# A change to a kernel

A Trainium2 kernel in Tile. Each change is traced through the code before it is run; then its result is given, and at the end why.

## The inputs

From the reference program:

~~~python
D_MODEL = 1024
BATCH = 1
SEQ = 1024
DEPTH = 1
NSA_HEADS = 8
NSA_KV_HEADS = 2
NSA_HEAD_DIM = 64
NSA_GROUP = NSA_HEADS // NSA_KV_HEADS
NSA_WIDTH = NSA_HEADS * NSA_HEAD_DIM
CMP_BLOCK = 32
CMP_STRIDE = 16
SLC_BLOCK = 64
SLC_TOPK = 16
WINDOW = 512
Q_BLOCK = 128
FORCE_SCORE = 1e4
NEG_INF = -1e30
RWKV_HEADS = 8
RWKV_HEAD_DIM = 64
RWKV_WIDTH = RWKV_HEADS * RWKV_HEAD_DIM
DECAY_RANK = 64
ICLR_RANK = 64
VRES_RANK = 32
GATE_RANK = 128
LNX_EPS = 1e-5 * RWKV_HEAD_DIM
D_FF = 2816
CONV_WIDTH = 3
EPS = 1e-6
NSA_Q_COLS = NSA_WIDTH
NSA_KV_COLS = NSA_KV_HEADS * NSA_HEAD_DIM
NSA_GATE_COLS = NSA_HEADS * 3
RWKV_SPLITS = (RWKV_WIDTH, RWKV_WIDTH, RWKV_WIDTH, DECAY_RANK, ICLR_RANK, GATE_RANK)
RWKV_COLS = sum(RWKV_SPLITS)
MERGE_COLS = 2 * D_MODEL
IN_SPLITS = (NSA_Q_COLS, NSA_KV_COLS, NSA_KV_COLS, NSA_KV_COLS, NSA_KV_COLS, NSA_KV_COLS, NSA_KV_COLS, NSA_GATE_COLS, RWKV_COLS, MERGE_COLS)
IN_COLS = sum(IN_SPLITS)
kernel_name = 'nsa_rwkv7_gated_hybrid'
~~~

The reference program's inputs, by name, type and shape:

~~~text
x: float32 [1, 1024, 1024]
norm_mix: float32 [1, 1024]
norm_ffn: float32 [1, 1024]
w_in: float32 [1, 1024, 5144]
qk_gain: float32 [1, 4, 64]
cmp_pe: float32 [1, 2, 32, 64]
cmp_w1: float32 [1, 2, 32, 64, 64]
cmp_w2: float32 [1, 2, 64, 64]
rwkv_mu: float32 [1, 1792]
rwkv_w0: float32 [1, 512]
rwkv_w_up: float32 [1, 64, 512]
rwkv_a0: float32 [1, 512]
rwkv_a_up: float32 [1, 64, 512]
rwkv_g_up: float32 [1, 128, 512]
rwkv_k_k: float32 [1, 512]
rwkv_k_a: float32 [1, 512]
rwkv_r_k: float32 [1, 8, 64]
rwkv_ln_w: float32 [1, 512]
rwkv_ln_b: float32 [1, 512]
vres_v0: float32 [0, 512]
vres_v1: float32 [0, 512, 32]
vres_v2: float32 [0, 32, 512]
proj_nsa: float32 [1, 512, 1024]
proj_rwkv: float32 [1, 512, 1024]
w_out: float32 [1, 1024, 1024]
ffn_up: float32 [1, 1024, 5632]
ffn_conv: float32 [1, 3, 5632]
ffn_down: float32 [1, 2816, 1024]
~~~

## The kernel

This version passes the check below. Parts that the changes do not touch are left out, as marked.

~~~python
from contextlib import ExitStack
import numpy as np
import concourse.bass as bass
import concourse.tile as tile
from concourse import mybir
F32 = mybir.dt.float32
FR = mybir.dt.float32r
F16 = mybir.dt.float16
BF = mybir.dt.bfloat16
AF = mybir.ActivationFunctionType
ALU = mybir.AluOpType
AX = mybir.AxisListType
PSUM = bass.MemoryType.PSUM
DRAM = bass.MemoryType.DRAM
S = 1024
# ... lines 16 to 22 left out
HF = 1
# ... lines 24 to 28 left out
LB = dict(zk=2, lw=2)
KB = dict(AR=3, GRB=3, X=2, UV=3, BK=2, GA=2, bonus=3)
SOLV = 1
ENG = dict(kk="V", kh="G", ka="G", e1="G", t1="V", c3="V", b1="V", b0="V", yc="V", uv="V", wt="A", tz="G", w1="A", w2="A")
WTAG = "B"
FST = None
RBANK = {"P": [0, 1]}
PF1, PF2, UW, BOFF = 10000, 10000, 300, 500
SOLP = ()
LAG = 1
NMF = 8
NLE = 4
PHM = 3
PHA = ()
NZS = 3
KY = (0, 1, 0, 0, 0)
OTAG = "A"
RTAG = "M"
VPA = 3
VPB = 1
VAT = (0, 0, 1)
# ... lines 50 to 56 stand in the diff
KT = 5
GAPS = (1, 1, 3)
SVP = 20000
SVI = 1
NE = 6
WV = (3, 99, 1)
WK = (0, 200)
LV = 20
NEW = 4
TSTEPS = [(0, 0), (0, 1), (1, 1), (2, 2), (2, 3), (3, 3)]
PFD = 5
DSEQ = "nnsnsnsn"
GD = 6
# ... lines 70 to 76 stand in the diff
XT = ("hhi_6", "hlo_5", "hlo_6", "hlo_7")
HT = ("hhi_4", "hlo_4", "hhi_5", "hhi_0", "hhi_7", "hlo_0", "hhi_1", "hlo_1", "hhi_2", "hlo_2", "hhi_3", "hlo_3", "g2h",
      "g2l", "g3h", "g3l")
WS = 256.0
WI = 1.0 / WS
CW = -0.5 * float(np.exp(-0.5))
LN2 = 0.6931471805599453
PAR = {}
_n = 0
for _k, _c in (("norm_mix", 8), ("norm_ffn", 8), ("gain", 4), ("mu", 14), ("w0", 4), ("a0", 4), ("k_k", 4),
# ... lines 87 to 97 left out
NMB = CST["gm"][0]
# ... lines 99 to 156 left out
def build(tc, D, dbg=None, upto=99):
    nc = tc.nc
    V, A, G, T = nc.vector, nc.scalar, nc.gpsimd, nc.tensor
    dbg = dbg or {}
    def load(t, src):
        return nc.sync.dma_start(t, src)
    with ExitStack() as ctx:
        def pool(name, bufs=1, space=None, stack=ctx, **kw):
            if space is not None:
                kw["space"] = space
            return stack.enter_context(tc.tile_pool(name=name, bufs=bufs, reuse_waits="tile", **kw))
        cp = pool("cst")
        pall = pool("ps", 1, PSUM).tile([128, 4096], F32, name="pall")
        wp = pool("w")
# ... lines 171 to 176 left out
        mus = cp.tile([128, PAR["mu"][1]], F32, name="mus")
        def P(name, j=0):
            o = PAR[name][0]
            return par[:, o + j:o + j + 1]
# ... lines 181 to 187 left out
        G.memset(epst[:, 1:2], LNX_EPS)
        identh = cp.tile([128, 128], F16, name="identh")
        V.tensor_copy(identh, ident)
        identm = cp.tile([128, 128], F16, name="identm")
        V.tensor_scalar(identm, ident, 60000.0, None, op0=ALU.mult)
        banks = {"P": [0, 1], "M": [2, 3], "A": [4, 5], "B": [6, 7]}
        def ps(tag):
# ... lines 195 to 207 stand in the diff
                pst = ExitStack()
                prep = pool("pre", 1, stack=pst, side="right")
        H = [slice(0, 512), slice(512, 1024)]
        def rstd_of(h, pss, rstd):
            A.activation(rstd[:, H[h]], pss, AF.Ln, bias=epst[:, 0:1], scale=1.0 / 1024)
            A.activation(rstd[:, H[h]], rstd[:, H[h]], AF.Exp, scale=-0.5)
        tanh = [None]
        def logexp(ins=None):
            if tanh[0] is not None:
                with tc.issue_after(ins or tanh[0]):
                    A.preload_act_table_set("natural_log_exp_and_others")
# ... lines 219 to 230 stand in the diff
            t_ = pool_ or wp
            n = nk if pool_ else 8
            hi = t_.tile([128, n, 128], F16, name="whi", bufs=2)
            lo = t_.tile([128, n, 128], F16, name="wlo", bufs=2)
            raw = t_.tile([128, n, 128], F32, name="wraw", bufs=2)[:, :nk]
            lastw[0] = load(raw, src).ins
            A.activation(hi[:, :nk], raw, AF.Copy, scale=WS)
            wk[0] += 1
            V.scalar_tensor_tensor(lo[:, :nk], raw, WS, hi[:, :nk], op0=ALU.mult, op1=ALU.subtract)
            return hi, lo
        lastm = [None]
        def mm3(ps, whi, wlo, xhi, xlo, nk, first=0):
            n = 0
            early = [(k, a, b) for k in range(first) for a, b in ((whi, xhi), (whi, xlo), (wlo, xhi))]
            for k, a, b in early + [(k, whi, b) for k in range(first, nk) for b in (xhi, xlo)] + [
                    (k, wlo, xhi) for k in range(first, nk)]:
                lastm[0] = T.matmul(ps, a[:, k], ks_(b, k), start=(n == 0), stop=(n == 3 * nk - 1)).ins
# ... lines 248 to 268 left out
        def run(g):
            if g is not None:
                for _ in g:
                    pass
        def passes(src, xhi, xlo, nk, evac, halves=(0, 1), tag="P"):
            hi, lo = src if isinstance(src, tuple) else wload(src, nk)
# ... lines 275 to 278 left out
        def project(*a, **kw):
            run(passes(*a, **kw))
# ... lines 281 to 283 left out
        z_d = dr.tile([14, 128, S], F32, name="z_d")
# ... lines 285 to 297 left out
        pd = cp.tile([128, 30], F32, name="pd")
# ... lines 299 to 304 left out
        V.tensor_scalar(pd[:, 26:30], par[:, o:o + 4], -0.5, 1.0, op0=ALU.mult, op1=ALU.add)
        o = PAR["mu"][0]
        V.tensor_scalar(mus, par[:, o:o + 14], WI, None, op0=ALU.mult)
        V.tensor_scalar(pd[:, 0:14], pd[:, 0:14], WI, None, op0=ALU.mult)
        for q_ in ("gain", "conv"):
            o, n_ = PAR[q_]
            V.tensor_scalar(par[:, o:o + n_], par[:, o:o + n_], WI, None, op0=ALU.mult)
        ast = ExitStack()
        ap_ = pool("att", 1, stack=ast, side="right")
        cb = ap_.tile([128, NMB - 256], F16, name="cb")
        def C(name):
            o, n = CST[name]
            return cb[:, o - 256:o - 256 + n]
        Vs = ap_.tile([128, 8, 2, 130], F16, name="Vs")
        Vw = ap_.tile([128, 8, 2, 130], F16, name="Vw")
        Vc = ap_.tile([128, 1, 2, 130], F16, name="Vc")
        G.memset(Vs[:, :, :, 64:65], 1.0)
        G.memset(Vw[:, :, :, 64:65], 1.0)
# ... lines 323 to 345 stand in the diff
            t_ = {"s": ("t1", "cum"), "r": ("e2", "BK"), "n": ("km", "kk")}[x][kr[0] % 2]
            return prep.tile([128, 512], F32, name="k" + x, tag=t_, bufs=1)
        def qtile(x):
            return AQ["p"].tile([128, 512], F32, name="q" + x, tag={"s": "nsq", "n": "nsq", "r": "nrs"}[x], bufs=2)
        def rms64(px, n, gcol, out, mk):
            sq = mk("s")
            logexp(A.activation(sq[:, :n], px, AF.Square, scale=WI).ins)
            pss = ps(RTAG)
            T.matmul(pss[:, :n], blk, sq[:, :n], start=True, stop=True)
            rs = mk("r")
            A.activation(rs[:, :n], pss[:, :n], AF.Ln, bias=epst[:, 0:1], scale=1.0 / 64)
            A.activation(rs[:, :n], rs[:, :n], AF.Exp, scale=-0.5)
            V.scalar_tensor_tensor(out, px, gcol, rs[:, :n], op0=ALU.mult, op1=ALU.mult)
        WT = D["w_t"]
        kst1, kst2 = {}, {}
        for nm, n in (("s", S), ("w", S), ("c", 128)):
            for g in range(2):
                kst1[nm, g] = ap_.tile([128, n], F16, name=f"k1{nm}{g}")
                kst2[nm, g] = ap_.tile([128, n], F16, name=f"k2{nm}{g}")
        def kstack(nm, br, kh, kl):
            n = kh.shape[1]
            so = PAR["sel"][0] + br
            for g in range(2):
                own = slice(64 * g, 64 * g + 64)
                oth = slice(64 - 64 * g, 128 - 64 * g)
                nc.sync.dma_start(kst1[nm, g][own], kh[own])
# ... lines 372 to 378 stand in the diff
            n_ = NMB - 256
            for i in range(4):
                w_ = min(512, n_ - 512 * i)
                load(cl4[i][:, :w_], D["cst"][:, 256 + 512 * i:256 + 512 * i + w_])
                G.tensor_scalar(cb[:, 512 * i:512 * i + w_], cl4[i][:, :w_], 6.0e-26, 0.0, op0=ALU.mult, op1=ALU.add)
            z = tmp.tile([128, 2240], F32, name="zp", tag="wnl")
            zp = [z[:, 528 * g:528 * g + 528].rearrange("p (l n) -> p l n", n=66) for g in range(2)]
            cw1 = [[prep.tile([128, 8, 64], F32, name=f"cw1{kv}{j}", tag=t_) for j, t_ in enumerate(tg_)]
                   for kv, tg_ in enumerate((("zk", "lw"), ("zr", "al")))]
            cw2 = tmp.tile([128, 2, 128], F32, name="cw2")
            pe = tmp.tile([128, 2, 16], F32, name="pe")
            load(pe, D["pe"])
            G.memset(cw2, 0.0)
            for g in range(2):
                for kv in range(2):
                    load(cw2[64 * g:64 * g + 64, kv, 64 * g:64 * g + 64], D["cw2"][kv])
            V.tensor_scalar(cw2[:, 0], cw2[:, 0], WS, None, op0=ALU.mult)
            for kv in range(2):
# ... lines 397 to 401 left out
            for kv in range(2):
# ... lines 403 to 405 left out
                def ev(h, pj):
                    for g in range(2):
                        for r in range(2):
                            dst = zp[g][64 * r:64 * r + 64, :, 1 + 32 * h:33 + 32 * h]
                            src = pj[64 * g:64 * g + 64].rearrange("p (n l r) -> p l n r", l=8, r=2)[:, :, :, r]
                            if r == g:
                                A.activation(dst, src, AF.Copy, scale=WI)
                            else:
                                V.tensor_scalar(dst, src, WI, None, op0=ALU.mult)
                project(W01[kv], hhi, hlo, 8, ev, tag="PB"[kv])
                yield KY[kv]
                ph = ps("A")
                for l in range(16):
                    j, c = divmod(l, 8)
                    for g in range(2):
                        T.matmul(ph[64 * g:64 * g + 64, j:j + 64], cw1[kv][j][:, c], zp[g][:, c, 2 * j:2 * j + 64],
                                 start=(l == 0), stop=(l == 15), skip_group_check=True)
                cb_ = tmp.tile([128, 1], F32, name="cvb", bufs=2)
                A.activation(cb_, ph[:, 0:1], AF.Copy)
                V.tensor_add(cb_, cb_, ph[:, 64:65])
                hid = tmp.tile([128, 63], F32, name="hid", bufs=2)
                V.tensor_scalar(hid, ph[:, 1:64], cb_, None, op0=ALU.add)
                th = tmp.tile([128, 63], F32, name="th")
                A.activation(th, hid, AF.Exp, scale=-1.0)
                V.tensor_scalar(th, th, 1.0, None, op0=ALU.add)
# ... lines 431 to 436 stand in the diff
                    pk = ps(PKT[0])
                    T.matmul(pk[:, 0:63], cw2[:, 0], hid, start=True, stop=True)
                    rms64(pk[:, 0:63], 63, P("gain", 1), kcn[:, 0:63], ktile)
                    kch = tmp.tile([128, 128], F16, name="kch")
                    kcl = tmp.tile([128, 128], F16, name="kcl")
                    V.tensor_copy(kch, kcn)
                    V.tensor_sub(kcl, kcn, kch)
                    kstack("c", 2, kch, kcl)
                else:
                    pv = ps(PKT[1])
                    T.matmul(pv[0:63, 0:128], hid, cw2[:, 1], start=True, stop=True)
# ... lines 448 to 466 stand in the diff
            load(wn, D["w_n"])
            wnh = tmp.tile([128, 8, 280], F16, name="wnh", tag="wnh")
            wnl = tmp.tile([128, 8, 280], F16, name="wnl", tag="wnl")
            G.tensor_scalar(wn, wn, WS, 0.0, op0=ALU.mult, op1=ALU.add)
            A.activation(wnh, wn, AF.Copy)
            G.tensor_sub(wnl, wn, wnh)
            for t in range(8):
                pn = ps("A")
                tk = slice(t % 4 * 128, t % 4 * 128 + 128)
                n = 0
                for k in range(8):
                    with tc.issue_after(pms[min(VPA * t + VPB, len(pms) - 1)]) if k == 0 and VPA else ExitStack():
                        for a, b in ((hhi, wnh), (hlo, wnh), (hhi, wnl)):
                            T.matmul(pn[:, 0:280], a[t // 4][k][:, tk], b[:, k], start=(n == 0), stop=(n == 23))
                            n += 1
                for j, vt in ((0, Vs), (1, Vw)):
                    src = pn[:, 128 * j:128 * j + 128].rearrange("p (g d) -> p g d", g=2)
                    A.activation(vt[:, t, :, 0:64], src, AF.Copy, scale=WI)
                    V.scalar_tensor_tensor(vt[:, t, :, 65:129], src, WI, vt[:, t, :, 0:64], op0=ALU.mult,
                                           op1=ALU.subtract)
                A.activation(gat[:, t], pn[:, 256:280], AF.Exp, scale=-WI)
            V.tensor_scalar(gat, gat, 1.0, None, op0=ALU.add)
        Mt = []
        qpair = {}
        mark = {}
        def qproj(i, tag="P", mk=None):
            mk = mk or qtile
            qh = AQ["q"].tile([128, S], F16, name="qh", bufs=2)
            ql = AQ["q"].tile([128, S], F16, name="ql", bufs=2)
            def ev(h, pj):
                qn = mk("n")
                rms64(pj, 512, P("gain", 0), qn, mk)
                if 'qn' in dbg:
                    nc.sync.dma_start(dbg['qn'][i][:, H[h]], qn)
                A.activation(qh[:, H[h]], qn, AF.Copy)
                V.tensor_sub(ql[:, H[h]], qn, qh[:, H[h]])
# ... lines 503 to 509 stand in the diff
                Mt.append(m)
            kst = ExitStack()
            AQ["k"] = pool("ktmp", 1, stack=kst, side="right")
            yield from kphase()
            yield KY[4]
            for i in range(4):
                qh, ql = qpair.pop(i)
                for g in range(2):
                    head = 4 * g + i
                    own = slice(64 * g, 64 * g + 64)
                    oth = slice(64 - 64 * g, 128 - 64 * g)
                    qd = AQ["q"].tile([128, S], F16, name="qd", bufs=3)
                    q2 = AQ["q"].tile([128, S], F16, name="q2", bufs=3)
# ... lines 523 to 529 stand in the diff
                    for br, nm in ((0, "s"), (1, "w")):
                        for t in range(8):
                            lo_ = 0 if br == 0 else max(0, t - 4)
                            nb = t + 1 - lo_
                            tk = slice(t * 128, t * 128 + 128)
                            for x, b0 in enumerate(range(0, nb, 4)):
                                b1 = min(nb, b0 + 4)
                                extra = []
                                if b1 == nb:
                                    extra.append((nb - 1, "md"))
                                if br == 1 and t >= 4 and b0 == 0:
                                    extra.append((0, "me"))
                                pm = ps("M")
                                pmi = T.matmul(pm[:, 0:(b1 - b0) * 128], qd[:, tk],
                                         kst1[nm, g][:, (lo_ + b0) * 128:(lo_ + b1) * 128],
                                         start=True, stop=not extra)
                                pms.append(pmi.ins)
                                for j, (b, mk) in enumerate(extra):
                                    T.matmul(pm[:, (b - b0) * 128:(b - b0) * 128 + 128], identm, C(mk),
                                             start=False, stop=(j == len(extra) - 1))
                                V.reduce_max(mp[:, x, br, t:t + 1], pm[:, 0:(b1 - b0) * 128], axis=AX.X)
                        if (i, g, br) == VAT:
                            vnat()
# ... lines 553 to 559 stand in the diff
                        T.matmul(pm[:, t * 64:t * 64 + 64], qd[:, t * 128:t * 128 + 128], kst1["c", g][:, 0:64],
                                 start=(t == 0), stop=False, skip_group_check=True)
                    T.matmul(pm, identm, C("mc"), start=False, stop=True, skip_group_check=True)
                    V.reduce_max(mp[:, 0, 2, :], pm.rearrange("p (t n) -> p t n", n=64), axis=AX.X)
                    mx = AQ["q"].tile([128, 3, 8], F32, name="mx", bufs=2)
                    V.tensor_max(mx, mp[:, 0], mp[:, 1])
                    V.tensor_scalar(mx, mx, -4.0e6, -1.0 / 64, op0=ALU.max, op1=ALU.mult)
                    M = Mt[(2 * i + g) % 2]
# ... lines 568 to 570 left out
                    for h in range(2):
                        pm = ps("M")
                        for t in range(4):
                            T.matmul(pm[:, t * 128:t * 128 + 128], M[:, 4 * h + t], identh, start=(t == 0),
                                     stop=(t == 3), skip_group_check=True)
                        A.activation(q2[oth, H[h]], pm[oth], AF.Copy)
                    if g == 0:
                        onat = AQ["p"].tile([128, 8, 128], F32, name="onat", bufs=2)
                    for br, nm in ((0, "s"), (1, "w"), (2, "c")):
                        vt = (Vs, Vw, Vc)[br]
                        nkey = 128
                        for h in range(2):
# ... lines 583 to 586 left out
                            for kb in kbs:
# ... lines 588 to 590 left out
                                b0 = 4 * h
# ... lines 592 to 601 left out
                                pa = ps("A")
                                ins = T.matmul(pa[0:nkey, rg], kst1[nm, g][:, ks], qd[:, tg], start=True, stop=False)
# ... lines 604 to 624 left out
                            gi = (head * 3) + (1, 2, 0)[br]
                            V.scalar_tensor_tensor(cf, pov[:, :, 64], 1e-30, gat[:, 4 * h:4 * h + 4, gi],
# ... lines 627 to 630 left out
                            if br == 0:
                                V.tensor_tensor(dst, pov[:, :, 0:64], cbr, op=ALU.mult)
                            else:
                                ot = AQ["p"].tile([128, 4, 64], F32, name="ot", bufs=2)
                                V.tensor_tensor(ot, pov[:, :, 0:64], cbr, op=ALU.mult)
                                G.tensor_add(dst, dst, ot)
                            yield (0.6, 0.6, 0.15)[br]
                for h in range(2):
                    pt = ps(OTAG)
                    for t in range(4):
                        T.transpose(pt[:, t * 128:t * 128 + 128], onat[:, 4 * h + t], ident)
                    oT = AQ["p"].tile([128, 512], F32, name="oT", bufs=1)
                    A.activation(oT, pt, AF.Copy)
# ... lines 644 to 649 stand in the diff
                z = FP["f"].tile([128, 512], F32, name="zs", bufs=NZS)
                A.activation(z, pj, AF.Copy, scale=pd[:, gi:gi + 1])
                V.scalar_tensor_tensor(z[:, 1:512], pj[:, 0:511], mus[:, gi:gi + 1], z[:, 1:512],
                                       op0=ALU.mult, op1=ALU.add)
                if h == 0:
                    A.activation(last, pj[:, 511:512], AF.Copy)
                else:
                    V.scalar_tensor_tensor(z[:, 0:1], last, mus[:, gi:gi + 1], z[:, 0:1], op0=ALU.mult, op1=ALU.add)
                nc.sync.dma_start(z_d[gi][:, H[h]], z)
            yield from passes(WT[8 + gi], hhi, hlo, 8, ev)
        def mproj(m, halves):
            def ev(h, pj):
                sg = FP["f"].tile([128, 512], F32, name="zs", bufs=NZS)
                tanh[0] = A.activation(sg, pj, AF.Tanh, scale=0.5 * WI).ins
                nc.sync.dma_start(sg_d[m][:, H[h]], sg)
            yield from passes(WT[22 + m], hhi, hlo, 8, ev, halves)
# ... lines 666 to 672 left out
        def reload(src):
            hi, lo = ktiles(FP["h"], "hhi"), ktiles(FP["h"], "hlo")
# ... lines 675 to 694 left out
                pj = {m: ps("P") for m in ms}
# ... lines 696 to 701 left out
        def oprep():
            ob["hi"] = [FP["h"].tile([128, 512], F16, name=f"ohi{k}", tag=f"hhi_{k}") for k in range(4)]
            ob["lo"] = [FP["h"].tile([128, 512], F16, name=f"olo{k}", tag=f"hlo_{k}") for k in range(4)]
# ... lines 705 to 712 left out
                V.tensor_sub(ob["lo"][k], t, ob["hi"][k])
            for _ in range(GAPS[1]):
                yield "gap"
        def gated(ms, h, hi, lo, s1, yt, pool_=None):
# ... lines 717 to 720 left out
                pj.append(ps("PB"[h]))
# ... lines 722 to 727 left out
        YS = (("fu", "fu"), ("hhi_4", "fu"), ("hhi_5", "yx"), ("hhi_0", "hlo_0"), ("hhi_1", "hlo_1"),
              ("hhi_2", "hlo_2"), ("hhi_3", "hlo_3"), ("hhi_7", "hlo_4"))
        def ysplit(m):
# ... lines 731 to 733 left out
            hi, lo = (half(t, n) for t, n in zip(YS[m], ("yh", "yl")))
# ... lines 735 to 739 left out
            yield from gated(ms, 0, ob["hi"], ob["lo"], [FP["f"].tile([128, 512], F32, name="zs", bufs=NZS) for _ in ms],
                             [ob["y"][m] for m in ms])
# ... lines 742 to 744 left out
        def yprep():
            for m in range(YE, 8):
                ysplit(m)
            ob["sq"] = FP["f"].tile([128, 512], F32, name="sq0", tag="sq0")
        def wout0(m):
            hi, lo = wload(D["w_out"][m], 8)
            xr = FP["h"].tile([128, 512], F32, name=f"xr{m}", tag=XT[m % 4])
            load(xr, D["xT"][m][:, H[0]])
            pj = ps("P")
# ... lines 754 to 760 left out
            else:
                sq = FP["f"].tile([128, 512], F32, name="zs", bufs=NZS)
                ob["sqi"] = A.activation(sq, xr, AF.Square).ins
                if m < 7:
                    G.tensor_add(ob["sq"], ob["sq"], sq)
                ob["sq7"] = sq
        h2g = [None] * 8
        def norm0():
            pss = ps("P")
# ... lines 770 to 775 left out
            hi, lo, los = [None] * 8, [None] * 8, []
            for n, k in enumerate(NK):
                hi[k], lo[k] = (FP["g" if n > 5 else "h"].tile([128, 512], F16, name=f"h2{c}0_{k}", tag=HT[2 * n + x])
# ... lines 779 to 785 left out
                src = t
# ... lines 787 to 796 left out
        def ffn0(i, tags="PP", gate=None, evac=None):
            uv, us, ws, pjs = [], [], [], []
            for o in range(2):
                us.append(FP["f"].tile([128, 512], F32, name="fu", bufs=3))
# ... lines 801 to 833 left out
        def prelude(j, h):
# ... lines 835 to 860 left out
            E("kh").tensor_mul(km, km, zk)
            E("t1").tensor_mul(zr, zr, km)
            nc.sync.dma_start(rk_d[j][:, H[h]], zr)
            BK = prep.tile([128, 4, 4, 64], F32, name="BK", bufs=1)
            E("b1").tensor_tensor(BK[:, :, 1:3, :], c2(km), c2(cum), op=ALU.mult)
            yield
            logexp()
            pk = ps("P")
# ... lines 869 to 876 left out
            E("b0").tensor_tensor(BK[:, :, 0:4:3, :], c2(al), c2(cum), op=ALU.mult)
            nc.sync.dma_start(units(bk_d)[:, :, j].rearrange("n p q s -> p n q s"), BK)
            yield
            pn = [ps("P"), ps("P")]
# ... lines 881 to 895 left out
        def loraproj():
# ... lines 897 to 904 left out
            whi = [pt("lhi0", "t1"), pt("lhi1", "cum"), FP["f"].tile([128, 512], FR, name="lhi2", tag="yx")]
            wlo, wlg = pt("llo", "zk"), pt("llg", "lw")
# ... lines 907 to 913 left out
            for h in range(2):
                if h:
                    xw = prep.tile([128, 2, 512], FR, name="lxw", tag="BK", bufs=1)
                    xs_ = [xw[:, 0], xw[:, 1], pt("lxg", "e2")]
                else:
                    xs_ = [pt("lx0", "zr"), pt("lx1", "al"), pt("lx2", "km")]
# ... lines 920 to 938 left out
                for j in range(4):
                    jc = slice(j * 128, j * 128 + 128)
                    for q in range(3):
                        pj, x = ps("P"), xs_[q]
# ... lines 943 to 952 left out
                        else:
                            o_ = 14 + 4 * q + j
                            tanh[0] = A.activation(t, pj, AF.Tanh, scale=0.5, bias=pd[:, o_:o_ + 1]).ins
                            c_ = (CW, 0.5)[q]
                            if q == 1:
                                t2 = FP["f"].tile([128, 512], F32, name="zs", bufs=NZS)
                                G.tensor_scalar(t2, t, pd[:, 22 + j:23 + j], pd[:, 26 + j:27 + j], op0=ALU.mult,
                                                op1=ALU.add)
                                nc.sync.dma_start(km_d[j][:, H[h]], t2)
                            G.tensor_scalar(t, t, c_, c_, op0=ALU.mult, op1=ALU.add)
                        nc.sync.dma_start((lw_d, al_d, gt_d)[q][j][:, H[h]], t)
                    if j in LY:
                        yield
            logexp()
        def step(gen):
            next(gen, None)
# ... lines 969 to 975 stand in the diff
                fillers += [(step, g_), rest.pop(0), (step, g_), rest.pop(0), (step, g_)]
        fillers += rest
        def stream(gen, start):
            p = start
            while True:
                old = tc.cur_priority
                tc.cur_priority = p
                w = next(gen, None)
                p = tc.cur_priority
                tc.cur_priority = old
# ... lines 986 to 989 left out
        def after():
            pass
        def fill1():
# ... lines 993 to 1000 left out
            fprio[0] = tc.cur_priority if FST is None or not fprio[1:] else fprio[0] + FST
            tc.cur_priority = old
# ... lines 1003 to 1009 left out
        p0 = tc.cur_priority
        fprio[0] = p0 + PF1
        weave(stream(attention(), p0), RATE1)
        while fillers:
            fill1()
        tc.cur_priority = p0 + 30000
        fillers += [(mproj, m_, (1,)) for m_ in range(NMF, 16)] + [(nsaprep,)] + [
            (nproj, 0, 1)] + [(nproj, m) for m in range(2, 8)] + [(oprep,), (rproj, 0, 1)] + [
                (rproj, m) for m in range(2, 8)] + [
# ... lines 1019 to 1024 stand in the diff
        banks["C"] = banks["B"]
        rst = ExitStack()
        rp = pool("rw", 1, stack=rst, side="right")
        hst[0].close()
        FP["g"] = pool("g0", 1, stack=hst[1])
        rl = pool("rl", 1, stack=rst)
        gmk = rp.tile([128, 192], F32, name="gmk")
        load(gmk, D["cst"][:, CST["gm"][0]:CST["gm"][0] + 192])
# ... lines 1033 to 1038 left out
        for j in range(4):
            G.tensor_scalar(blkr[:, j], blk, P("r_k", j), 0.0, op0=ALU.mult, op1=ALU.add)
        lo64, hi64 = slice(0, 64), slice(64, 128)
# ... lines 1042 to 1053 left out
        def nm(name, shape=(128, 512), bufs=2):
# ... lines 1055 to 1061 left out
        def prefetch(n):
            AR = nm("AR", (128, 2, 512), KB["AR"])
            BK = nm("BK", (128, 4, 4, 64), KB["BK"])
# ... lines 1065 to 1071 left out
        def solve(k):
# ... lines 1073 to 1088 left out
            TZ, TN = sq4("TZ", 3 * k), sq4("TN", 3 * k + 1)
# ... lines 1090 to 1093 left out
        def front(n):
# ... lines 1095 to 1122 left out
            TZ, TN = solved[n // 4]
            n8 = n % 4 * 8
            for o in range(2):
                for b in range(2):
                    r_ = slice(64 * o + 32 * b, 64 * o + 32 * b + 32)
                    dst, src = TT64[n % 3][r_, :, 32 * b:32 * b + 32], TZ[r_, :, n8:n8 + 8].rearrange("p t u -> p u t")
# ... lines 1129 to 1162 left out
        def back(U):
# ... lines 1164 to 1193 left out
            pa = [ps("A"), ps("A")]
# ... lines 1195 to 1207 left out
            pq = [ps("A"), ps("A")]
            for p in range(4):
                for hd in range(2):
                    for o in range(2):
                        br, u = B64[o], 2 * p + hd
# ... lines 1213 to 1223 left out
            for o in range(2):
                for p in range(4):
                    for hd in range(2):
                        T.matmul(pS[o][B64[hd], p * 64:p * 64 + 64], GRB[:, p, hd, o, 64:128],
                                 UV[o][:, 2 * p + hd], start=once("S", o, hd), stop=(o == 0 and n == 0),
                                 skip_group_check=True)
# ... lines 1230 to 1242 left out
            gs = rl.tile([128, 3, 8], F32, name="gs", bufs=2)
# ... lines 1244 to 1318 left out
        tc.cur_priority = p0 + 30000
# ... lines 1320 to 1359 left out
        with ExitStack() as st:
            tp_ = pool("rt", 1, stack=st)
            rstd = tp_.tile([128, 512], F32, name="rstd")
            pss = ps("M")
            for m in range(8):
                def ev(h, pj):
                    V.scalar_tensor_tensor(x2[m], pj, 0.5 * WI, x2[m], op0=ALU.mult, op1=ALU.add)
                project(D["w_out"][m], [None, yhi], [None, ylo], 8, ev, (1,), tag="A")
                sq = sqs if m == 0 else yp.tile([128, 512], F32, name="sq", bufs=2)
# ... lines 1369 to 1377 left out
            last = None
            for k in range(8):
                hf = tf("T4%s%d" % ("hl"[k // 4], k % 4)).tile([128, 512], F32, name=f"hf{k}", tag="T4%s%d" % ("hl"[k // 4], k % 4)) if HF else tp_.tile([128, 512], F32, name="hf", bufs=4)
# ... lines 1381 to 1383 left out
                last = V.tensor_sub(h2lo[1][k], hf, h2hi[1][k]).ins
# ... lines 1385 to 1419 left out
        def tprep(k):
            def split(j, t):
                hi = tf(f"T{j}").tile([128, 512], F16, name=f"T{j}h{k}", tag=f"T{j}h{k}")
                lo = tf(f"T{j}").tile([128, 512], F16, name=f"T{j}l{k}", tag=f"T{j}l{k}")
# ... lines 1424 to 1426 left out
            def diff(j, a, b, tag):
                t = FP["f"].tile([128, 512], F32, name=f"t{j}", tag=tag, bufs={"fu": 3}.get(tag, 1))
                V.tensor_sub(t, a, b)
                return t
# ... lines 1431 to 1444 left out
        def wraw(src, scale="A", behind=None):
            rn_[0] += 1
            x_ = rn_[0] // 2 % 2
            raw = (wp, fp)[x_].tile([128, 8, 128], F32, name="wraw", bufs=2)
# ... lines 1449 to 1455 left out
        def split8(raw, ph, pl, th, tl, ks=slice(0, 8), e=None, **kw):
            hi = ph.tile([128, 8, 128], F16, name=th, **kw)
            lo = pl.tile([128, 8, 128], F16, name=tl, **kw)
# ... lines 1459 to 1474 left out
        lo4, hi4 = slice(0, 4), slice(4, 8)
        def prep_up(i):
            ra, rb = ((fp, wp)[i % 2].tile([128, 8, 128], F32, name="wraw", bufs=2) for _ in range(2))
# ... lines 1478 to 1493 left out
        for i in range(NE):
# ... lines 1495 to 1502 left out
            for o in range(2):
# ... lines 1504 to 1506 left out
                hi, lo = wq.pop(0)
# ... lines 1508 to 1520 left out
        def prod(bank, w, o_, xs_, start):
            n = 0
            for k, wi, xi in [(k, 0, x_) for k in range(4) for x_ in (0, 1)] + [(k, 1, 0) for k in range(4)]:
                T.matmul(bank, w[wi][:, o_ + k], xs_[k][xi], start=start and n == 0, stop=n == 11,
                         skip_group_check=True)
                n += 1
        b11 = [(h2hi[0][k], h2lo[0][k]) for k in range(4)]
        b21 = [(h2hi[0][k], h2lo[0][k]) for k in range(4, 8)]
        b22 = [(h2hi[1][k], h2lo[1][k]) for k in range(4, 8)]
# ... lines 1530 to 1547 left out
        for _ in range(2):
            next(g_)
        def last(i, w, ua, cc):
            b0 = cc[:, 0:512]
# ... lines 1552 to 1562 left out
        for i in range(NE, 22):
            g_ = prep_up(i + 1) if i < 21 else iter([None] * 4)
            ca, cb_ = (pall[:, b_:b_ + 1024] for b_ in (1024 * (i % 2), 2048 + 1024 * (i % 2)))
            a0, a1, b0, b1 = ca[:, 0:512], ca[:, 512:1024], cb_[:, 0:512], cb_[:, 512:1024]
# ... lines 1567 to 1591 left out
        t_ = lt_[0]
        for m in range(4, 8):
            for h in range(2):
                acc[m, h] = fp.tile([128, 512], F32, name=f"acc{m}{h}", tag=f"T3{'hl'[h]}{m - 4}")
# ... lines 1596 to 1601 left out
        def flush(keep=0):
            while len(todo) > keep:
                todo.pop(0)()
        def pset(n):
            r = []
            for _ in range(n):
# ... lines 1608 to 1610 left out
                r.append([tf(t).tile([128, 512], F16, name="hh" + t[2], tag=t) for t in tags])
            return r
        def slot():
            n = wn_[0] % 4
            wn_[0] += 1
            if n % 2 == 0:
                return [wp.tile([128, 8, 128], F16, name=t, bufs=2) for t in ("whi", "wlo")]
            return [fp.tile([128, 8, 128], F16, name=t, bufs=2) for t in (("s12h", "s12l"), ("s34h", "s34l"))[n // 2]]
        def cut(dst, src, e):
            A.activation(dst[0], src, AF.Copy)
            e.tensor_sub(dst[1], src, dst[0])
        def plain(i0):
# ... lines 1623 to 1635 left out
            for m in range(8):
                for h in range(2):
                    pj = ps("PBAM"[(2 * m + h) % 4])
                    n = 0
                    for hs, (dh, dl) in zip(hd_, wd_):
                        hh, hl = hs[h]
# ... lines 1642 to 1651 left out
        def combined(i0, first, last):
            B, W = [], []
# ... lines 1654 to 1670 left out
            def sums(n_):
                for kp in range(2):
                    def tsum(kp=kp):
                        b11, b12, b21, b22 = B[kp]
                        t = tt[kp][n_] = f32t(FP["f"], FT, [128, 512], "tq")
                        x, y = ((b12, b11), (b22, tt[kp][0]), (b22, b12), (b21, tt[kp][1]))[n_]
                        V.tensor_sub(t, x, y)
                    def wsum(kp=kp):
                        w1, w2 = W[kp]
                        u = ss[kp][n_] = f32t(fp, UT, [128, 4, 128], "sq_")
                        if n_ == 0:
                            V.tensor_add(u, w1[:, hi4], w2[:, hi4])
                        elif n_ == 1:
                            V.tensor_sub(u, ss[kp][0], w1[:, lo4])
                        elif n_ == 2:
                            V.tensor_sub(u, w1[:, lo4], w1[:, hi4])
                        else:
                            V.tensor_sub(u, w2[:, lo4], ss[kp][1])
                    todo.extend([tsum, wsum])
# ... lines 1690 to 1793 left out
_OUT = (8, 128, S)
# ... lines 1795 to 1799 left out
    D = {k: nc.dram_tensor(k, a.shape, mybir.dt.from_np(a.dtype), kind="ExternalInput").ap() for k, a in arrays.items()}
# ... lines 1801 to 1805 left out
~~~

## The check

Each version is built for the chip and then run in the instruction-level simulator with its race detector on. The run must end, and the outputs must be finite and agree with the reference within bounds. A version can fail by a data race, a semaphore race, a deadlock, NaN or inf, wrong values, a read of memory that it has not written, or a refusal by the build. The simulator fills memory that was never written with NaN and refuses most reads of bytes that still belong to an earlier tile. Tile gives a tile its slot at its first write; tiles of one tag take their slots in the order in which the code first writes them, while other ready work may be reordered; a deadlock over slots is found when the kernel is built. The race detector takes semaphore waits and drains, with what follows from them, as order. Queue order serves between TensorE's matmuls and transposes, except in the row-tile case below; on another engine it does not order a compute instruction's write after an earlier compute instruction's read, whatever the distance. It also counts as data races, when nothing orders them, two engines on one PSUM bank and 32-partition quadrant, reads included; two matmuls from different row tiles of one tiling mode into one bank and quadrant; and two Pool instructions in which different Q7 cores both read or both write the same 16 partitions, the cores being counted from each operand's start partition. A wait on an engine's compute instruction covers its earlier compute instructions. Most reads of SBUF or PSUM bytes last written under another tensor's name are refused, padding included.

## Change 1, to the kernel above

~~~diff
--- before.py
+++ after.py
@@ -50,7 +50,6 @@
 PKT = "MM"
 QPOS = (1, 1)
 MARK = (3, 1, 2, 0)
-NPOOL = ()
 YE = 3
 DPS = (12, 6, 6, 6, 6, 9, 12, 12, 12)
 DI = 40
@@ -70,7 +69,13 @@
 GE = 6
 GV = 0
 HL = 2
-FO = (12, 13, "L", 0, "L", 8, "L", 4, "L")
+FO = ("L", 2, "L", 6, "L", 10, "L")
+ZX = (12, 13)
+ZP = ((0, 4), (8, 9), (1, 5))
+TV = (0,)
+SB = ((0, 1), (6, 7))
+XQ = (("qh", "ql"), ("qd", "q2"), ("qd", "q2"), ("qd", "q2"))
+QB = dict(qh=2, ql=2, qd=3, q2=3)
 LY = (3,)
 KL = 2
 NK = (4, 5, 6, 7, 0, 1, 2, 3)
@@ -195,13 +200,17 @@
             b = banks[tag]
             b.append(b.pop(0))
             return pall[:, 512 * b[-1]:512 * b[-1] + 512]
-        def ktiles(p, name):
-            return [p.tile([128, 512], F16, name=f"{name}_{k}", tag=f"{name}_{k}") for k in range(8)]
+        def ktiles(p, name, w=1):
+            ts = [p.tile([128, 512 * w], F16, name=f"{name}_{k}", tag=f"{name}_{k}") for k in range(8)]
+            return ts if w == 1 else [[t[:, 512 * x:512 * x + 512] for t in ts] for x in range(w)]
         hst = [ExitStack(), ExitStack()]
         hhi, hlo = [None, None], [None, None]
         for h in (1, 0):
             hp = pool(f"h{h}", 1, stack=hst[h])
-            hhi[h], hlo[h] = ktiles(hp, "hhi"), ktiles(hp, "hlo")
+            if h == 1:
+                (hhi[1], t13h), (hlo[1], t13l) = ktiles(hp, "hhi", 2), ktiles(hp, "hlo", 2)
+            else:
+                hhi[0], hlo[0] = ktiles(hp, "hhi"), ktiles(hp, "hlo")
             if h == 1:
                 FP = {"h": hp, "f": pool("fill", 1, stack=hst[1])}
             else:
@@ -219,12 +228,15 @@
             tanh[0] = None
         def ks_(t, k):
             return t[k] if isinstance(t, list) else t[:, k]
-        def normed(h, xs, gname, rstd, hi, lo, tmp):
+        def normed(h, xs, gname, rstd, hi, lo):
+            los = []
             for k in range(8):
-                hf = tmp.tile([128, 512], F32, name="hf", bufs=3)
-                V.scalar_tensor_tensor(hf, xs[k][:, H[h]], P(gname, k), rstd[:, H[h]], op0=ALU.mult, op1=ALU.mult)
+                hf = xs(k, h)
+                with tc.issue_after(los[k - 2]) if k > 1 else ExitStack():
+                    V.scalar_tensor_tensor(hf, hf, P(gname, k), rstd[:, H[h]], op0=ALU.mult, op1=ALU.mult)
                 A.activation(ks_(hi[h], k), hf, AF.Copy)
-                (G if k in NPOOL else V).tensor_sub(ks_(lo[h], k), hf, ks_(hi[h], k))
+                los.append(V.tensor_sub(ks_(lo[h], k), hf, ks_(hi[h], k)).ins)
+            return los[-1]
         lastw = [None]
         wk = [0]
         def wload(src, nk, pool_=None):
@@ -323,23 +335,31 @@
         G.memset(Vc, 0.0)
         G.memset(Vc[:, :, :, 64:65], 1.0)
         gat = ap_.tile([128, 8, 24], F32, name="gat")
+        AQ, pms = {}, []
+        AQ["q"] = pool("attq", 1, stack=ast, side="right")
+        sst = ExitStack()
+        sx = pool("sx", 1, stack=sst)
         with ExitStack() as st:
             xp = pool("x", 1, stack=st)
             W01 = []
-            xs = [xp.tile([128, S], F32, name=f"x{k}") for k in range(8)]
+            xa = [sx.tile([128, S], F32, name=f"x{k}", tag=f"t{k}") for k in range(4)]
+            xb = [[AQ["q"].tile([128, 512], F32, name=f"x{k}{h}", tag=XQ[k - 4][h], bufs=QB[XQ[k - 4][h]])
+                   for h in range(2)] for k in range(4, 8)]
+            def xs(k, h):
+                return xa[k][:, H[h]] if k < 4 else xb[k - 4][h]
             for h in range(2):
                 for k in range(8):
-                    load(xs[k][:, H[h]], D["xT"][k][:, H[h]])
+                    load(xs(k, h), D["xT"][k][:, H[h]])
                 W01.append(wload(D["w_t"][h], 8))
             rstd = xp.tile([128, S], F32, name="rstd")
             for h in range(2):
                 pss = ps("M")
                 for k in range(8):
                     sq = xp.tile([128, 512], F32, name="sq", bufs=3)
-                    A.activation(sq, xs[k][:, H[h]], AF.Square)
+                    A.activation(sq, xs(k, h), AF.Square)
                     T.matmul(pss, ones, sq, start=(k == 0), stop=(k == 7))
                 rstd_of(h, pss, rstd)
-                normed(h, xs, "norm_mix", rstd, hhi, hlo, xp)
+                lastlo = normed(h, xs, "norm_mix", rstd, hhi, hlo)
         kr = [0]
         def ktile(x):
             kr[0] += x == "s"
@@ -372,7 +392,97 @@
                 nc.sync.dma_start(kst1[nm, g][oth], kl[own])
                 nc.sync.dma_start(kst2[nm, g][own], kh[own])
                 V.tensor_copy(kst2[nm, g][oth], par[oth, so:so + 1].to_broadcast([64, n]))
-        AQ, pms = {}, []
+        TS = [[None] * 4 for _ in range(4)]
+        def tsums():
+            fin = [lastlo]
+            def diff(o, a, b):
+                with tc.issue_after(fin[0]):
+                    return V.tensor_sub(o, a, b)
+            def cut(n, j, t, hi, lo):
+                A.activation(hi, t, AF.Copy)
+                (V if n in TV else G).tensor_sub(lo, t, hi)
+                TS[n][j] = hi, lo
+            b11, b12, b21, b22 = ([xs(j + 4 * a, h) for j in range(4)] for a, h in ((0, 0), (0, 1), (1, 0), (1, 1)))
+            for j in range(4):
+                diff(b11[j], b12[j], b11[j])
+                cut(0, j, b11[j], t13h[j], t13l[j])
+            for j in range(4):
+                diff(b12[j], b22[j], b12[j])
+                diff(b22[j], b22[j], b11[j])
+                cut(2, j, b12[j], t13h[j + 4], t13l[j + 4])
+            for n, b in ((1, b22), (3, b21)):
+                for j in range(4):
+                    if n == 1:
+                        TS[3][j] = sx.tile([128, 4, 512], F16, name=f"t24_{j}", tag=f"t{j}")
+                    else:
+                        diff(b[j], b[j], b22[j])
+                    t24 = TS[3][j] if n == 1 else t24s[j]
+                    cut(n, j, b[j], t24[:, n - 1], t24[:, n])
+                if n == 1:
+                    t24s = list(TS[3])
+        def spairs(pairs):
+            b11, b21, b22 = ([(hhi[h][k], hlo[h][k]) for k in range(o, o + 4)] for h, o in ((0, 0), (0, 4), (1, 4)))
+            lo4, hi4 = slice(0, 4), slice(4, 8)
+            def cut(hi, lo, src):
+                A.activation(hi, src, AF.Copy, scale=WS)
+                V.scalar_tensor_tensor(lo, src, WS, hi, op0=ALU.mult, op1=ALU.subtract)
+                return hi, lo
+            def two(p, n, tags, bufs=1):
+                return (p.tile([128, n, 128], F16, name=t_, bufs=bufs) for t_ in tags)
+            def sums(q):
+                ra, rb = (wp.tile([128, 8, 128], F32, name="wraw", bufs=2) for _ in range(2))
+                load(ra, WT[q[0]])
+                lastw[0] = load(rb, WT[q[1]]).ins
+                s1 = FP["f"].tile([128, 4, 128], F32, name="s1", tag="sq0")
+                G.tensor_add(s1, rb[:, lo4], rb[:, hi4])
+                w1 = cut(*two(sx, 4, ("s1h", "s1l")), s1)
+                wa = cut(*two(wp, 8, ("whi", "wlo"), 2), ra)
+                G.tensor_sub(rb[:, lo4], ra[:, lo4], rb[:, lo4])
+                G.tensor_sub(ra[:, lo4], s1, ra[:, lo4])
+                G.tensor_sub(ra[:, hi4], ra[:, hi4], ra[:, lo4])
+                return w1, wa, cut(*two(sx, 8, ("s24h", "s24l")), ra), rb
+            def prod(bank, w, o, xs_, start):
+                n = 0
+                for k, wi, xi in [(k, 0, x_) for k in range(4) for x_ in (0, 1)] + [(k, 1, 0) for k in range(4)]:
+                    T.matmul(bank, w[wi][:, o + k], xs_[k][xi], start=start and n == 0, stop=n == 11,
+                             skip_group_check=True)
+                    n += 1
+            def keep(src):
+                t = FP["f"].tile([128, 512], F32, name="sk", tag="fu", bufs=3)
+                A.activation(t, src, AF.Copy)
+                return t
+            late = None
+            nxt = sums(pairs[0])
+            for x, q in enumerate(pairs):
+                ev = q[2]
+                w1, wa, w24, rb = nxt
+                b0, b1 = (pall[:, 512 * b_:512 * b_ + 512] for b_ in SB[x % 2])
+                prod(b1, w1, 0, TS[0], True)
+                u5 = keep(b1)
+                prod(b0, wa, 0, b11, True)
+                A.activation(b1, b0, AF.Copy)
+                if late:
+                    late()
+                w3 = cut(*two(wp, 8, ("whi", "wlo"), 2), rb)
+                prod(b0, wa, 4, b21, False)
+                ev(0, 0, b0)
+                prod(b1, w24, 0, TS[1], False)
+                u2 = keep(b1)
+                G.tensor_add(u2, u2, u5)
+                bx = ps("A")
+                prod(bx, w24, 4, b22, True)
+                if x + 1 < len(pairs):
+                    nxt = sums(pairs[x + 1])
+                V.tensor_add(u2, bx, u2)
+                ev(0, 1, u2)
+                prod(b1, w3, 0, TS[2], False)
+                V.tensor_add(u5, b1, u5)
+                def late(b1=b1, w3=w3, ev=ev, u5=u5):
+                    prod(b1, w3, 4, TS[3], False)
+                    ev(1, 0, b1)
+                    ev(1, 1, u5)
+                yield
+            late()
         def kphase():
             tmp = AQ["k"]
             cl4 = [prep.tile([128, 512], F32, name=f"cl{i}", tag=t_) for i, t_ in enumerate(("km", "kk", "t1", "cum"))]
@@ -431,6 +541,11 @@
                 V.reciprocal(th, th)
                 V.tensor_mul(hid, th, hid)
                 hids.append(hid)
+                if kv == 0:
+                    pt_ = tc.cur_priority
+                    tsums()
+            for z_ in ZX:
+                run(zproj(z_))
             tanh[0] = tanh[0] or hids
             for kv, hid in enumerate(hids):
                 if kv == 0:
@@ -448,19 +563,23 @@
                     src = pv[0:63, 0:128].rearrange("p (g d) -> p g d", g=2)
                     A.activation(Vc[0:63, 0, :, 0:64], src, AF.Copy)
                     V.tensor_sub(Vc[0:63, 0, :, 65:129], src, Vc[0:63, 0, :, 0:64])
-            for nm, br, wi, gi in (("s", 0, 2, 2), ("w", 1, 3, 3)):
-                if br:
-                    qproj(0, "A", ktile)
-                kh = tmp.tile([128, S], F16, name="kh")
-                kl = tmp.tile([128, S], F16, name="kl")
-                def ev(h, pj):
-                    kn = ktile("n")
-                    rms64(pj, 512, P("gain", gi), kn, ktile)
-                    A.activation(kh[:, H[h]], kn, AF.Copy)
-                    V.tensor_sub(kl[:, H[h]], kn, kh[:, H[h]])
-                project(WT[wi], hhi, hlo, 8, ev, tag="PB"[br])
-                kstack(nm, br, kh, kl)
-                yield KY[2 + br]
+            khl = [[tmp.tile([128, S], F16, name=f"k{c}{x}") for c in "hl"] for x in range(2)]
+            def kev(x, h, src):
+                kn = ktile("n")
+                rms64(src, 512, P("gain", 2 + x), kn, ktile)
+                A.activation(khl[x][0][:, H[h]], kn, AF.Copy)
+                V.tensor_sub(khl[x][1][:, H[h]], kn, khl[x][0][:, H[h]])
+                if (h, x) in ((1, 0), (1, 1)):
+                    kstack("sw"[x], x, *khl[x])
+            qs_ = [[AQ["q"].tile([128, S], F16, name=n_, bufs=2) for n_ in ("qh", "ql")] for _ in range(2)]
+            def qev(x, h, src):
+                qn = ktile("n")
+                rms64(src, 512, P("gain", 0), qn, ktile)
+                A.activation(qs_[x][0][:, H[h]], qn, AF.Copy)
+                V.tensor_sub(qs_[x][1][:, H[h]], qn, qs_[x][0][:, H[h]])
+                qpair[x] = qs_[x]
+            for _ in spairs([(2, 3, kev), (4, 5, qev)] + [(8 + a, 8 + b, zev((a, b))) for a, b in ZP]):
+                pass
         def vnat():
             tmp = AQ["k"]
             wn = tmp.tile([128, 8, 280], F32, name="wn", tag="wn")
@@ -503,7 +622,6 @@
             project(WT[4 + i], hhi, hlo, 8, ev, tag=tag)
             qpair[i] = (qh, ql)
         def attention():
-            AQ["q"] = pool("attq", 1, stack=ast, side="right")
             for i in range(2):
                 m = AQ["q"].tile([128, 8, 128], F16, name=f"Mt{i}")
                 G.memset(m, 0.0)
@@ -523,7 +641,7 @@
                     nc.sync.dma_start(qd[own], qh[own])
                     nc.sync.dma_start(qd[oth], qh[own])
                     nc.sync.dma_start(q2[own], ql[own])
-                    if (g, 0) == QPOS and i < 3:
+                    if (g, 0) == QPOS and 0 < i < 3:
                         qproj(i + 1)
                     mp = AQ["q"].tile([128, 2, 3, 8], F32, name="mp", bufs=2)
                     G.memset(mp[:, 1], -3.0e38)
@@ -553,7 +671,7 @@
                             kst.close()
                             AQ["p"] = pool("attp", 1, stack=ast, side="right")
                         yield 0.4
-                    if (g, 1) == QPOS and i < 3:
+                    if (g, 1) == QPOS and 0 < i < 3:
                         qproj(i + 1)
                     pm = ps("M")
                     for t in range(8):
@@ -644,6 +762,22 @@
                     nc.sync.dma_start(onsa_d[i][:, H[h]], oT)
                     if "oT" in dbg:
                         nc.sync.dma_start(dbg["oT"][i][:, H[h]], oT)
+        def zev(gs):
+            last = {}
+            def ev(x, h, src):
+                gi = gs[x]
+                z = FP["f"].tile([128, 512], F32, name="zs", bufs=NZS)
+                A.activation(z, src, AF.Copy, scale=pd[:, gi:gi + 1])
+                V.scalar_tensor_tensor(z[:, 1:512], src[:, 0:511], mus[:, gi:gi + 1], z[:, 1:512],
+                                       op0=ALU.mult, op1=ALU.add)
+                if h == 0:
+                    last[x] = FP["f"].tile([128, 1], F32, name="zlast", bufs=2)
+                    A.activation(last[x], src[:, 511:512], AF.Copy)
+                else:
+                    V.scalar_tensor_tensor(z[:, 0:1], last[x], mus[:, gi:gi + 1], z[:, 0:1], op0=ALU.mult,
+                                           op1=ALU.add)
+                nc.sync.dma_start(z_d[gi][:, H[h]], z)
+            return ev
         def zproj(gi):
             last = FP["f"].tile([128, 1], F32, name="zlast", bufs=2)
             def ev(h, pj):
@@ -969,7 +1103,8 @@
         mp_ = [(mproj, m_, (0, 1) if m_ < NMF else (0,)) for m_ in range(16)]
         lo_ = loraproj()
         fillers = [(step, lo_) if f_ == "L" else (zproj, f_) for f_ in FO]
-        rest = [(zproj, q_ + j_) for j_ in range(1, 4) for q_ in (0, 4, 8) if q_ + j_ not in FO] + mp_
+        rest = [(zproj, q_ + j_) for j_ in range(4) for q_ in (0, 4, 8)
+                if q_ + j_ not in FO and all(q_ + j_ not in p_ for p_ in ZP)] + mp_
         for j_ in range(4):
             for h_ in range(2):
                 g_ = prelude(j_, h_)
@@ -1019,6 +1154,7 @@
                 (yprep,)] + [(wout0, m) for m in range(8)] + [(norm0,)] + [(ffn0, i, FT0[i % 2]) for i in range(NEW)]
         ast.close()
         pst.close()
+        sst.close()
         if upto < 4:
             return
         banks.update(RBANK)
~~~

### Trace

1. The diff, hunk by hunk.
- Constants: `NPOOL` goes. `FO` loses 12, 13, 0, 8, 4 and gains 2, 6, 10. `ZX`, `ZP`, `TV`, `SB`, `XQ`, `QB` are new.
- `ktiles(..., w)`: the h1 tiles become [128,1024] F16, and their second halves are `t13h`, `t13l`.
- `normed`: normalises in place in x.
- Prologue: `attq` opens early. Pool `sx` (left) holds x0..x3 in tags t0..t3. x4..x7 sit in the qh/ql/qd/q2 slots.
- `tsums`, `spairs`: a seven-product scheme in banks 0, 1, 6, 7 and tag A, with tags sq0, fu, whi, wlo, wraw, s1h/s1l, s24h/s24l.
- `kphase`: calls `tsums`, runs zproj 12 and 13, and replaces the key projections, query projections 0 and 1, and six z projections.
- `attention`: `qproj(i + 1)` only for 0 < i < 3.
- `zev`, the filler list, `sst.close()`.

2. Algebra of the moving side. With b11, b12 as k 0..3 and b21, b22 as k 4..7, for halves 0 and 1: `diff(b11[j], b12[j], b11[j])` gives T1 = B12−B11. `diff(b12[j], b22[j], b12[j])` gives T3 = B22−B12. `diff(b22[j], b22[j], b11[j])` gives T2 = B22−T1, since b11 already holds T1. For n = 3, `diff(b[j], b[j], b22[j])` gives B21−T2, which is −T4. No original is read after its overwrite: B12 is last needed for T3 and B22 for T2.

3. Algebra of the weights. `s1` = A21+A22. `wa` is cut from `ra` before its overwrite. Then rb low = A11−A21 (S3), ra low = S1−A11 (S2), ra high = A12−S2 (S4). rb high stays A22.
Outputs: b0 = A11·B11 + A12·B21 = C11. b1 = P1, then +S2·T2. u2 = b1 + P5 + S4·B22 = C12. b1 + S3·T3 + P5 goes to u5 = C22. `prod(b1, w3, 4, TS[3], False)` adds A22·(−T4), giving C21. Every cut carries `scale=WS`, and evacuations multiply by WI. The values agree.

4. Does the ScalarE seed `A.activation(b1, b0, AF.Copy)` survive a matmul without start? The Trainium skill's PSUM page says that engine writes leave the written bits alone and that a matmul adds where the bit is set. `prod(b1, w1, 0, TS[0], True)` has just written all 512 columns in all quadrants of b1, so the bits are set. No start=True reaches b1 before `late()`: the next pair uses the other entry of `SB`, `ps("A")` gives banks 4 and 5, and rms64 uses M, banks 2 and 3. No yield of `kphase` lies inside the pair loop. The seed is kept.

5. Bank sharing across engines. Every access goes through slices of `pall`, and Tile orders pairs of engines on one bank. Pair 2 returns to banks 0 and 1 after `late()` of pair 0, which runs in pair 1. `V.tensor_add(u2, bx, u2)` and `V.tensor_add(u5, b1, u5)` each have one PSUM input. The Pool instructions `G.tensor_add(u2, u2, u5)`, the sums and the cuts are all in SBUF. Legal.

6. Slots, whi/wlo with two buffers: wa0, w3_0, wa1, w3_1, wa2. wa1 needs wa0, whose last reader is `prod(b0, wa, 4, ...)`, before `nxt = sums(...)`. w3_1 needs w3_0, read by `late()` of pair 0, which is called before `w3 = cut(...)` of pair 1. wraw: ra0 is last read by the s24 cut and rb0 by the w3 cut, both before the next loads. s1 and s24 are rewritten after their last `prod`.
fu, three slots: u5_0, u2_0, u5_1, then u2_1 takes a freed slot: u2_0 is used last in `ev(0, 1, u2)` of pair 0, and u5_0 is freed by `ev(1, 1, u5)` in `late()`. For a middle pair, x = 2, u5_2 needs a second freed slot, and u2_0 and u5_0 are both used last earlier in code. Last pair: the final `late()` frees the rest. No cycle.

7. t0..t3: `t24_j` takes its slot at its first cut, after x_j's last access, the T2 difference and T3 cut; all lie in the preceding loop. `TS[3][j]` first holds the tile and is saved in `t24s` before n = 3 overwrites it. Slices 0, 1 and 2, 3 are filled before use.
qh: x4's half 0 holds one slot and `qs_[0]` the other. `qs_[1]` waits for x4, last read in `tsums`, earlier in code. qd and q2 hold x5..x7 until `tsums`. Attention takes them later. Closed.

8. Who writes qpair? `qev` sets 0 and 1. `qproj` runs for i = 1 and 2, giving 2 and 3. Each is written before its `qpair.pop(i)`. `kev` calls `kstack` at h = 1 for each x, after h = 0: the order is (0,0), (0,1), (1,0), (1,1). `zev` keeps `last[x]` in the same order.

9. z coverage: 12, 13 in kphase; 0, 4, 8, 9, 1, 5 in pairs; 2, 6, 10 in `FO`; rest 3, 7, 11. That is 14 of 14. `rest` has 3 + 16 entries and 16 are popped. Four "L" steps remain, as before.

10. Can the first "L" run at `yield KY[1]`, weight 1, before `run(zproj(z_))`? Fillers formerly began with 12 and 13; now the first is a loraproj step, which uses prep tags t1, cum, zk, lw. If it ran there, it would hold t1 against ktile and could precede the write of z 12. `RATE1`, `weave`, `fill1` and the opening yields of `loraproj` are left out, so this stays possible and unproved.

11. Space while `ktmp` is open, bytes per partition: wp 16384; h pools 49152; sx 22528; prep, ten printed tags, 22528; fill above 16384; att 27016 plus cb above 3072; attq about 25152; ktmp about 33532; constants above 2600. The sum is near 218,300, about 213 KiB. The SBUF page gives 224 KiB active and about 208 KiB after the DMA scratch. The printed kernel issues no DMA from Pool, but whether this build reserves that scratch is in left-out lines, and so are some pools' tiles. The sum neither proves a fit nor a refusal.

12. Pool order: left, `sx` lies above h0, and `x` closes first. `sst.close()` comes before `hst[0].close()`. Right: pre, att, attq, ktmp, as before. The later users of tag hhi_k, [128,512], fit the wider slot and write before reading.

13. In-place `normed`: the square reads come before the overwrite in code, and Tile tracks both. `issue_after(los[k - 2])` points at an earlier VectorE instruction, as does `lastlo`. No backward edge.

14. Weighing. Algebra, written bits, slots and coverage close on printed lines. Two points stay open, the filler at `KY[1]` (read before write or deadlock) and the space total (refusal); both depend on left-out lines. The riskiest new access is the start=False product onto the seeded b1, closed by `prod(b1, w1, 0, TS[0], True)`. The forecast is a pass, with those two reservations.

Verdict before the run: it passes the check (chance of passing: 66 in 100).

### Result

The version deadlocked.

~~~text
DeadlockException: Deadlock detected!
Tile mp_3398 (needed by I-3399, InstMemset from kernel.py::647) is waiting for a slot of tag 'mp' (without tag= or offset=, a tile's tag is its name) of pool 'attq' (bufs=2); all of that tag's slots are held by mp_1566, mp_2630.
Tile ks_783 (needed by I-784, InstActivation from kernel.py::372) is waiting for a slot of tag 'cum' of pool 'pre' (bufs=1); all of that tag's slots are held by lhi1_600.
Tile ks_879 (needed by I-880, InstActivation from kernel.py::372) is waiting for a slot of tag 't1' of pool 'pre' (bufs=1); all of that tag's slots are held by lhi0_599.
Tile sk_1073 (needed by I-1074, InstActivation from kernel.py::452) is waiting for a slot of tag 'fu' of pool 'fill' (bufs=3); all of that tag's slots are held by sk_847, sk_900, sk_980.
Tile whi_1192 (needed by I-1194, InstActivation from kernel.py::427) is waiting for a slot of tag 'whi' (without tag= or offset=, a tile's tag is its name) of pool 'w' (bufs=2); all of that tag's slots are held by whi_1035, whi_1098.
Tile wraw_1242 (needed by I-1244, InstDMACopy from kernel.py::167) is waiting for a slot of tag 'wraw' (without tag= or offset=, a tile's tag is its name) of pool 'w' (bufs=2); all of that tag's slots are held by wraw_1089, wraw_1241.
If the tiles on a line above must be live at the same time, raise bufs= for their tag or give some of them another tag.
  line 1938, in kernel: with tile.TileContext(nc, schedule_with_timeline_sim=True) as tc:
~~~

## Trying a fix

Step 10 found it: the loraproj step now first in `FO` holds tags t1 and cum (`lhi0_599`, `lhi1_600`), where `ks_879` and `ks_783` wait. Later L steps come after `kphase`. The repair must admit no filler inside `kphase`; reordering `FO` would rest on the left-out `RATE1`.

~~~diff
--- before.py
+++ after.py
@@ -42,5 +42,5 @@
 PHA = ()
 NZS = 3
-KY = (0, 1, 0, 0, 0)
+KY = (0, 0, 0, 0, 0)
 OTAG = "A"
 RTAG = "M"
~~~

With every `KY` weight 0, the first loraproj step should start at a later yield of `attention`, after the last `ktile` tile, so t1 and cum stay free for `kphase`. This rests on the left-out `weave` running nothing at weight 0, as the other zero weights suggest. The waits on fu, whi, wraw and mp look like consequences. A race in the new code, hidden until now, remains the main risk. Chance of passing: 72 in 100.

The patched version passed the check.

The pass confirms that the filler at `KY[1]` was the fault and that the other waits followed from it. The patch cures the fault for the check and was not run on a chip. It gives up the filler work inside `kphase`. "The repair must admit no filler inside `kphase`" is too strong: before the change a `zproj` could run there, so a z projection first in `FO` might also do, which rests on left-out lines, as does the weight 0.

## Why change 1 failed

By the checker's rules, tiles of one tag are first written in code order, and a slot is freed only after its last accessor. The resumed h = 1 lora pass takes `lxw` in tag BK, behind the `rs` tile of the first `rms64` call. That tile needs the square, which waits for a lora slot; the lora matmuls are left out, so their part is likely. Formerly 12 and 13 opened `FO`.

On a chip. The build stops while the instructions are being ordered, so no program exists and nothing reaches a chip.

The trace in hindsight. Step 10 found the place and even wrote "it would hold t1 against ktile", then left it as "possible and unproved", and step 14 forecast a pass. The printed code leaned the other way: of the five `KY` entries only that one was nonzero, and the old `FO` opened with the two projections that the change moves into `kphase` as `ZX`.

The step also did not follow the cycle. The printed `lxw` in tag BK and the yield after j = 3, before the h = 1 pass, show why the lora tiles would likely not be freed.

Step 6's "No cycle" holds only if the pairs' `ev` calls can run, and here they could not. Step 14's count of the slots among the points that "close on printed lines" falls with it. Step 10's second fear, lora ahead of the write of z 12, was not tested: in the patched version the lora step likely comes after `ZX`.

To carry over. When a change reorders a filler list, check what the new first filler takes at every nonzero yield: if a generator keeps one-buffer tiles across its own yield, no code traced before it resumes may need those tags and also lie ahead of its remaining tiles.
